# A change to a kernel

A Trainium2 kernel in Tile. Each change is traced through the code before it is run; then its result is given, and at the end why.

## The inputs

From the reference program:

~~~python
D_MODEL = 2048
BATCH = 1
SEQ = 256
DEPTH = 1
N_META = 16
EPS = 1e-6
M_HEADS = 4
M_WIDTH = D_MODEL // 2
M_HEAD_DIM = M_WIDTH // M_HEADS
M_GATES = 4 * M_HEADS
M_CHUNK = 64
M_CONV = 3
PAD_LOG_I = -30.0
D_HEADS = 8
D_V_DIM = (D_MODEL // 2) // D_HEADS
D_QK_DIM = D_V_DIM // 2
D_WIDTH = D_HEADS * D_V_DIM
D_QK_WIDTH = D_HEADS * 2 * D_QK_DIM
Q_BLOCK = 128
ROPE_THETA = 500000.0
ROPE_DIM = D_QK_DIM // 4
N_BRANCH = 2
IN_WIDTH = 4 * M_WIDTH + M_GATES + 2 * D_QK_WIDTH + D_WIDTH + N_BRANCH * D_MODEL
FFN_DIM = 11 * D_MODEL // 4
FFN_CONV = 3
kernel_name = "hybrid_mlstm_diffattn_gated_merge"
_first_inputs = setup_inputs
_narrow_inputs = setup_inputs
~~~

The reference program's inputs, by name, type and shape:

~~~text
x: float32 [1, 256, 2048]
meta_tokens: float32 [16, 2048]
norm1_g: float32 [1, 2048]
w_in: float32 [1, 2048, 11280]
mlstm_conv_w: float32 [1, 3, 2048]
mlstm_gate_bias: float32 [1, 16]
mlstm_norm_g: float32 [1, 1024]
lambda_q1: float32 [1, 64]
lambda_k1: float32 [1, 64]
lambda_q2: float32 [1, 64]
lambda_k2: float32 [1, 64]
diff_subln_g: float32 [1, 128]
w_branch_m: float32 [1, 1024, 2048]
w_branch_d: float32 [1, 1024, 2048]
w_out: float32 [1, 2048, 2048]
norm2_g: float32 [1, 2048]
w_up: float32 [1, 2048, 11264]
ffn_conv_w: float32 [1, 3, 11264]
w_down: float32 [1, 5632, 2048]
norm_f_g: float32 [2048]
~~~

## The kernel

This version passes the check below.

~~~python
from contextlib import ExitStack, contextmanager
from itertools import chain
import numpy as np
import concourse.bass as bass
import concourse.tile as tile
from concourse import mybir
from concourse._compat import with_exitstack
F32 = mybir.dt.float32
F32R = mybir.dt.float32r
AF = mybir.ActivationFunctionType
ALU = mybir.AluOpType
AX = mybir.AxisListType
PSUM = bass.MemoryType.PSUM
P = 128
D = 2048
SEQ = 256
NM = 16
L = SEQ + NM
EPS = 1e-6
LAM_INIT = 0.2
T0 = 14
NT = L - T0
FF = 5632
NEG = -1e30
ST = [(0, 16), (16, 128), (144, 128)]
C_ID, C_SEL, C_RC, C_RS, C_E = 0, 128, 640, 912, 1184
C_N = 1186
Q0, K0, V0, O0, G0 = 0, 1024, 2048, 3072, 4096
DQ0, DK0, DV0, GM0, GD0 = 4112, 5136, 6160, 7184, 9232
F0c, F1c, B2c, F2c, B0c, B1c, WN = 0, 260, 516, 774, 902, 904, 1034
def constants():
    c = np.zeros((P, C_N), np.float32)
    c[:, C_ID:C_ID + P] = np.eye(P)
    for i, first in enumerate((0, 8, 4, 12)):
        for h in range(4):
            c[[first + h, 16 + first + h], C_SEL + i * P + 32 * h] = 1.0
    inv = (500000.0 ** (-np.arange(0, 16, 2, dtype=np.float32) / np.float32(16))).astype(np.float32)
    ang = (np.arange(L, dtype=np.float32)[:, None] * inv[None, :]).astype(np.float32)
    cos, sin = np.cos(ang.astype(np.float64)).T, np.sin(ang.astype(np.float64)).T
    c[:, C_RC:C_RC + L] = 1.0
    for m in (0, 64):
        c[m:m + 8, C_RC:C_RC + L] = cos
        c[m + 8:m + 16, C_RC:C_RC + L] = cos
        c[m:m + 8, C_RS:C_RS + L] = -sin
        c[m + 8:m + 16, C_RS:C_RS + L] = sin
    c[0:16:2, C_E] = 1.0
    c[1:16:2, C_E + 1] = 1.0
    return c
@with_exitstack
def hybrid_layer(ctx, tc, x, meta, norm1_g, w_in, conv_w, gate_bias, mnorm_g, lq1, lk1, lq2, lk2,
                 subln_g, w_bm, w_bd, w_out, norm2_g, w_up, fconv_w, w_down, normf_g, cst, out):
    nc = tc.nc
    V, S, PE, G = nc.vector, nc.scalar, nc.tensor, nc.gpsimd
    x, w_in, conv_w, gate_bias, mnorm_g = x[0], w_in[0], conv_w[0], gate_bias[0], mnorm_g[0]
    norm1_g, norm2_g, subln_g = norm1_g[0], norm2_g[0], subln_g[0]
    w_bm, w_bd, w_out, w_up, fconv_w, w_down = w_bm[0], w_bd[0], w_out[0], w_up[0], fconv_w[0], w_down[0]
    out = out[0]
    const = ctx.enter_context(tc.tile_pool(name="const", bufs=1))
    units = ctx.enter_context(tc.tile_pool(name="units", bufs=48))
    wraw = ctx.enter_context(tc.tile_pool(name="wraw", bufs=6))
    wspl = ctx.enter_context(tc.tile_pool(name="wspl", bufs=4))
    vsm = ctx.enter_context(tc.tile_pool(name="vsm", bufs=2))
    tmp = ctx.enter_context(tc.tile_pool(name="tmp", bufs=8))
    tmp2 = ctx.enter_context(tc.tile_pool(name="tmp2", bufs=5))
    rbp = ctx.enter_context(tc.tile_pool(name="rbp", bufs=5))
    rbs = ctx.enter_context(tc.tile_pool(name="rbs", bufs=1))
    small = ctx.enter_context(tc.tile_pool(name="small", bufs=8))
    pacc = ctx.enter_context(tc.tile_pool(name="pacc", bufs=3, space=PSUM))
    pone = ctx.enter_context(tc.tile_pool(name="pone", bufs=1, space=PSUM))
    ptwo = ctx.enter_context(tc.tile_pool(name="ptwo", bufs=2, space=PSUM))
    def unit(shape, dtype=F32):
        return units.tile([P] + shape, dtype, tag="u", name="u")
    def pair(n):
        return unit([2, n], F32R), unit([2, n], F32R)
    def r1(n=NT, dtype=F32):
        return tmp.tile([P, n], dtype, tag="r1", name="r1")
    def t2(shape, dtype=F32):
        return tmp2.tile([P] + shape, dtype, tag="t2", name="t2")
    def sm(n):
        return small.tile([P, n], F32, tag=f"sm{n}", name=f"sm{n}")
    def acc():
        return pacc.tile([P, 512], F32, tag="acc", name="acc")
    def one():
        return pone.tile([P, 512], F32, tag="one", name="one")
    def two():
        return ptwo.tile([P, 2, 512], F32, tag="two", name="two")
    def low(out, src, hi):
        V.tensor_tensor(out=out, in0=src, in1=hi.bitcast(F32), op=ALU.subtract)
    @contextmanager
    def in_order():
        traced = nc.cur_bb.bb.instructions
        start, last = len(traced), {}
        yield
        for i in traced[start:]:
            if i.engine in last:
                behind(i, last[i.engine])
            last[i.engine] = i
    KIND = {AF.Exp: 0, AF.Ln: 0, AF.Silu: 1, AF.Sigmoid: 2}
    table, since = [None], []
    def behind(i, earlier):
        tc.add_manual_dep(i, earlier.name, mybir.DependencyInfo(
            mybir.DependencyClass.NoSync, mybir.DependencyReason.DATA), reason="in order")
    def activation(out, in_, func, **kw):
        k = KIND[func]
        if k != table[0]:
            before, since[:] = since[:], []
            table[0] = k
            if k == 0:
                first = S.preload_act_table_set("natural_log_exp_and_others").ins
                for i in before:
                    behind(first, i)
                before = [first]
                since.append(first)
            a = S.activation(out, in_, func, **kw)
            for j in before:
                behind(a.ins, j)
        else:
            a = S.activation(out, in_, func, **kw)
            behind(a.ins, since[0])
        since.append(a.ins)
        return a
    def split(hi, lo, src):
        S.copy(hi, src)
        low(lo, src, hi)
    def mul(o, a, b, eng=V):
        eng.tensor_tensor(out=o, in0=a, in1=b, op=ALU.mult)
    def add(o, a, b, eng=V):
        eng.tensor_tensor(out=o, in0=a, in1=b, op=ALU.add)
    def product(o, terms, first=True, last=True):
        ops = []
        for a, b in terms:
            ops += [(a[0], b[0])] + ([(a[0], b[1])] if len(b) > 1 else []) + ([(a[1], b[0])] if len(a) > 1 else [])
        for i, (p, q) in enumerate(ops):
            PE.matmul(o, p, q, start=first and i == 0, stop=last and i == len(ops) - 1)
    blocks = [(w_in, 16, Q0 + 256 * b, 256, 4) for b in range(1, 4)]
    blocks += [(w_in, 16, c0 + 256 * b, 256, 4) for c0 in (K0, V0, DQ0, DK0, DV0) for b in range(4)]
    blocks += [(w_in, 16, GM0 + 256 * b, 256, 4) for b in range(8)]
    blocks += [(w_in, 16, O0 + 256 * b, 256, 4) for b in range(4)]
    blocks += [(w_in, 16, GD0 + 256 * b, 256, 4) for b in range(8)]
    blocks += [(w, 8, 256 * b, 256, 4) for b in range(8) for w in (w_bm, w_bd)]
    blocks += [(w_out, 16, 256 * b, 256, 4) for b in range(8)]
    PARTS = [(0, 24, [(512 * n, 512) for n in range(4)]),
             (24, 20, [(512 * n, 512) for n in range(3)] + [(1536, 256), (1792, 256)])]
    for f0, nf, groups in PARTS:
        blocks += [(w_up, 16, c0 + P * f, 256, 4) for f in range(f0, f0 + nf, 2) for c0 in (0, FF)]
        blocks += [(w_down[P * f0:P * (f0 + nf)], nf, c0, n, 1024 // n) for c0, n in groups]
    QUERY0 = [(w_in, k, 4, Q0, 256) for k in range(0, 16, 4)]
    pieces = list(QUERY0)
    pieces += [(src, k, nk, c0, n) for src, kt, c0, n, nk in blocks for k in range(0, kt, nk)]
    KEEP = len(pieces) - 5
    raw, ready, used = [], [], [0]
    def load(upto):
        while len(raw) < min(upto, len(pieces)):
            src, k, nk, c0, n = pieces[len(raw)]
            r = wraw.tile([P, nk, n], F32, tag="raw", name="raw")
            nc.sync.dma_start(out=r, in_=src.rearrange("(k p) c -> p k c", p=P)[:, k:k + nk, c0:c0 + n])
            raw.append(r)
    def prepare(upto):
        while len(ready) < min(upto, len(pieces)):
            i = len(ready)
            load(i + 1)
            nk, n = pieces[i][2], pieces[i][4]
            if i < KEEP:
                hi = wspl.tile([P, nk, n], F32R, tag="hi", name="hi")
                lo = wspl.tile([P, nk, n], F32R, tag="lo", name="lo")
                split(hi, lo, raw[i])
                ready.append([(hi[:, k], lo[:, k]) for k in range(nk)])
            else:
                pairs = [pair(n) for _ in range(nk // 2)]
                for j, (hi, lo) in enumerate(pairs):
                    split(hi, lo, raw[i][:, 2 * j:2 * j + 2, :])
                ready.append([(hi[:, k], lo[:, k]) for hi, lo in pairs for k in range(2)])
            raw[i] = None
    def weights(ahead=3):
        i = used[0]
        used[0] += 1
        prepare(i + ahead)
        if ahead:
            load(i + 6)
        w, ready[i] = ready[i], None
        return w
    later = []
    def flush():
        todo, later[:] = later[:], []
        for f in todo:
            f()
    def gemm(src, kt, c0, ncols, xs, t0, nt, evac):
        nk = 1024 // ncols
        accs = [acc() for _ in range(ncols // P)]
        for k0 in range(0, kt, nk):
            assert pieces[used[0]] == (src, k0, nk, c0, ncols) or pieces[used[0]][1:] == (k0, nk, c0, ncols)
            w = weights()
            for ci, a in enumerate(accs):
                for k in range(k0, k0 + nk):
                    wk = [p[:, ci * P:(ci + 1) * P] for p in w[k - k0]]
                    xk = [p[:, k % 2, t0:t0 + nt] for p in xs[k // 2]]
                    product(a[:, :nt], [(wk, xk)], first=(k == 0), last=(k == kt - 1))
            flush()
            if k0 + nk == kt:
                for ci, a in enumerate(accs):
                    evac(ci, a[:, :nt])
            yield
    def run(g):
        for _ in g:
            pass
    def weave(front, back):
        for _ in front:
            next(back, None)
        run(back)
    table[0] = 0
    since.append(S.preload_act_table_set("natural_log_exp_and_others").ins)
    vec = lambda a: a.rearrange("(a b) -> a b", b=P)
    n1 = r1(P)
    nc.sync.dma_start(out=n1[0:16, :], in_=vec(norm1_g))
    xm = rbs.tile([P, D], F32, tag="w", name="xm")
    nc.sync.dma_start(out=xm[0:NM, :], in_=meta)
    graw = r1(256).rearrange("p (k c) -> p k c", k=16)
    nc.scalar.dma_start(out=graw, in_=w_in[:, G0:G0 + 16].rearrange("(k p) c -> p k c", p=P))
    xin = []
    for c in range(4):
        cols = slice(512 * c, 512 * (c + 1))
        xc = rbp.tile([P, 2, 512], F32, tag="rb", name="xc")
        nc.sync.dma_start(out=xc, in_=x.rearrange("(t p) c -> p t c", p=P)[:, :, cols])
        xin.append([xm[:, cols], xc[:, 0, :], xc[:, 1, :]])
        load(c + 1)
    ident = const.tile([P, P], F32, name="ident")
    G.memset(ident, 0.0)
    G.affine_select(out=ident, in_=ident, pattern=[[-1, P]], compare_op=ALU.not_equal, fill=1.0, base=0,
                    channel_multiplier=1)
    prm = r1(P)
    for k in range(3):
        nc.sync.dma_start(out=prm[16 * k:16 * k + 16, :], in_=vec(conv_w[k]))
    nc.sync.dma_start(out=prm[48:64, :], in_=vec(norm2_g))
    nc.sync.dma_start(out=prm[64:72, :], in_=vec(mnorm_g))
    nc.sync.dma_start(out=prm[72:73, :], in_=vec(subln_g))
    sel = t2([512])
    nc.sync.dma_start(out=sel[0:32], in_=cst[0:32, C_SEL:C_RC])
    rope = unit([2, L])
    nc.sync.dma_start(out=rope, in_=cst[:, C_RC:C_E].rearrange("p (a t) -> p a t", a=2))
    evod = const.tile([P, 2], F32, name="evod")
    nc.sync.dma_start(out=evod, in_=cst[:, C_E:C_N])
    gb = const.tile([P, 1], F32, name="gb")
    V.memset(gb, 0.0)
    nc.sync.dma_start(out=gb[0:16, :], in_=gate_bias.rearrange("(a b) -> a b", b=1))
    eps = const.tile([P, 1], F32, name="eps")
    V.memset(eps, EPS)
    onesr = const.tile([P, P], F32R, name="ones")
    V.memset(onesr.bitcast(F32), 1.0)
    ones = onesr.bitcast(F32)
    selr = const.tile([P, 224], F32R, name="selr")
    V.memset(selr.bitcast(F32), 0.0)
    V.memset(selr[:, 96:97].bitcast(F32), 1.0)
    def rsqrt(r, ss, n, work, bias=eps):
        a, t = work
        activation(r, ss, AF.Ln, bias=bias, scale=1.0 / n)
        activation(r, r, AF.Exp, scale=-0.5)
        V.tensor_scalar(out=a, in0=ss, scalar1=1.0 / n, scalar2=bias, op0=ALU.mult, op1=ALU.add)
        V.scalar_tensor_tensor(out=t, in0=r, scalar=-0.5, in1=r, op0=ALU.mult, op1=ALU.mult)
        mul(t, t, a)
        V.scalar_tensor_tensor(out=r, in0=t, scalar=1.5, in1=r, op0=ALU.add, op1=ALU.mult)
    n1gT = const.tile([P, 16], F32, name="n1gT")
    pt = one()
    PE.transpose(pt[:, 0:16], n1[0:16, :], ident[0:16, 0:16])
    V.tensor_copy(n1gT, pt[:, 0:16])
    us = [pair(L) for _ in range(8)]
    ssq = const.tile([P, 3, 4], F32, name="ssq")
    V.memset(ssq, 1.0)
    gq = [None, acc(), acc()]
    wg = unit([16, 32], F32R)
    rB = const.tile([P, L], F32, name="rB")
    def turn(f):
        pf = one() if f % 4 == 0 else acc() if f % 4 == 2 else two()[:, 0, :]
        for s, (t0, rows) in enumerate(ST):
            PE.transpose(pf[:, t0:t0 + rows], xin[f // 4][s][:rows, P * (f % 4):P * (f % 4 + 1)], ident[:rows, :rows])
        hi, lo = (u[:, f % 2, :] for u in us[f // 2])
        S.activation(hi, pf[:, 0:L], AF.Copy, scale=n1gT[:, f:f + 1])
        V.scalar_tensor_tensor(out=lo, in0=pf[:, 0:L], scalar=n1gT[:, f:f + 1], in1=hi.bitcast(F32),
                               op0=ALU.mult, op1=ALU.subtract)
    def square(eng, xt, so):
        sc = t2([512])[:xt.shape[0]]
        if eng is S:
            S.activation(sc, xt, AF.Square, accum_out=so)
        else:
            V.scalar_tensor_tensor(out=sc, in0=xt, scalar=1.0, in1=xt, op0=ALU.mult, op1=ALU.mult, accum_out=so)
    def squares(c):
        for s, eng in enumerate(SQ[c]):
            n = ST[s][1]
            square(eng, xin[c][s][:n, :], ssq[:n, s, c:c + 1])
    SQ = [(S, S, V), (V, S, V), (S, V, V), (V, S, V)]
    with in_order():
        turn(0)
        turn(1)
        prepare(1)
        turn(2)
        turn(3)
        for k in range(16):
            if k % 4 == 0:
                wq = weights(0)
            for ci in range(2):
                product(gq[1 + ci][:, :L], [([p[:, P * ci:P * (ci + 1)] for p in wq[k % 4]], [p[:, k % 2, :] for p in us[k // 2]])],
                        first=(k == 0), last=(k == 15))
            if k < 12:
                turn(k + 4)
            if k % 4 == 1:
                prepare(k // 4 + 2)
            if k in (2, 5, 8, 10):
                squares((2, 5, 8, 10).index(k))
            if k == 10:
                split(wg[:, :, 0:16], wg[:, :, 16:32], graw)
            if k == 11:
                st, ss = sm(3), sm(3)
                V.tensor_reduce(out=st, in_=ssq, axis=AX.X, op=ALU.add)
                rsqrt(ss, st, D, (sm(3), sm(3)))
                dg = [r1(P) for _ in range(3)]
                for s, (t0, rows) in enumerate(ST):
                    V.tensor_scalar(out=dg[s][:rows, :rows], in0=ident[:rows, :rows], scalar1=ss[:rows, s:s + 1],
                                    scalar2=None, op0=ALU.mult)
            if k in (12, 14):
                prepare(k // 2)
        gq[0] = two()[:, 0, :]
        product(gq[0][0:32, :L], [((wg[:, k],), [p[:, k % 2, :] for p in us[k // 2]]) for k in range(8)], last=False)
        pr = one()
        for s, (t0, rows) in enumerate(ST):
            PE.matmul(pr[:, t0:t0 + rows], ones[:rows, :], dg[s][:rows, :rows], start=True, stop=True)
        S.copy(rB, pr[:, 0:L])
        product(gq[0][0:32, :L], [((wg[:, k],), [p[:, k % 2, :] for p in us[k // 2]]) for k in range(8, 16)], first=False)
    prepare(8)
    rQ = rB[:, T0:L]
    pt = one()
    PE.transpose(pt[:, 0:73], prm[0:73, :], ident[0:73, 0:73])
    prmT = const.tile([P, 73], F32, name="prmT")
    V.tensor_copy(prmT, pt[:, 0:73])
    cw = lambda k, f: prmT[:, 16 * k + f:16 * k + f + 1]
    n2g, mng, slg = (lambda f: prmT[:, 48 + f:49 + f]), (lambda f: prmT[:, 64 + f:65 + f]), prmT[:, 72:73]
    slg8 = const.tile([P, 1], F32, name="slg8")
    V.tensor_scalar(out=slg8, in0=slg, scalar1=1.0 - LAM_INIT, scalar2=None, op0=ALU.mult)
    for i in range(2):
        mul(rope[:, i, :], rope[:, i, :], rB, G)
    qs, ks = [], []
    def conv_silu(dst, f, r, nt):
        hi, lo = pair(nt)
        dst.append((hi, lo))
        def evac(ci, a):
            j = f + ci
            u, c = r1(nt), r1(nt)
            mul(u, a, r)
            S.activation(c, u, AF.Copy, scale=cw(1, j))
            V.scalar_tensor_tensor(out=c[:, 1:nt], in0=u[:, 0:nt - 1], scalar=cw(0, j), in1=c[:, 1:nt],
                                   op0=ALU.mult, op1=ALU.add)
            V.scalar_tensor_tensor(out=c[:, 0:nt - 1], in0=u[:, 1:nt], scalar=cw(2, j), in1=c[:, 0:nt - 1],
                                   op0=ALU.mult, op1=ALU.add)
            activation(c, c, AF.Silu)
            split(hi[:, ci, :], lo[:, ci, :], c)
        return evac
    put = conv_silu(qs, 0, rQ, NT)
    for ci in range(2):
        put(ci, gq[1 + ci][:, T0:L])
    gsb = r1(L)
    mul(gsb[0:32], gq[0][0:32, 0:L], rB[0:32])
    S.activation(gsb[0:32], gsb[0:32], AF.Identity, bias=gb[0:32], scale=1.0)
    aT = const.tile([P, 2, 3, 4], F32, name="aT")
    m = unit([2, L])
    rows = rbp.tile([P, WN], F32, tag="rb", name="rows")
    def decay_terms():
        pli, plf = two(), two()
        for d in range(2):
            PE.matmul(pli[:, d, :L], sel[0:32, d * P:(d + 1) * P], gsb[0:32], start=True, stop=True)
            PE.matmul(plf[:, d, :L], sel[0:32, (2 + d) * P:(3 + d) * P], gsb[0:32], start=True, stop=True)
        li, lf, e, y, w = (unit([2, L]) for _ in range(5))
        S.copy(lf, plf[:, :, :L])
        S.copy(li, pli[:, :, :L])
        S.activation(e, lf, AF.Abs)
        activation(e, e, AF.Exp, scale=-1.0)
        yield
        V.tensor_scalar(out=y, in0=e, scalar1=1.0, scalar2=None, op0=ALU.add)
        V.tensor_scalar(out=w, in0=y, scalar1=1.0, scalar2=None, op0=ALU.subtract)
        V.tensor_tensor(out=e, in0=e, in1=w, op=ALU.subtract)
        activation(y, y, AF.Ln)
        activation(w, y, AF.Exp, scale=-1.0)
        yield
        mul(e, e, w)
        yield
        add(e, e, y)
        yield
        V.scalar_tensor_tensor(out=lf, in0=lf, scalar=0.0, in1=e, op0=ALU.min, op1=ALU.subtract)
        yield
        V.tensor_tensor_scan(out=m[:, 0, :], data0=lf[:, 0, :], data1=li[:, 0, :], initial=0.0, op0=ALU.add, op1=ALU.max)
        V.tensor_tensor_scan(out=m[:, 1, ::-1], data0=lf[:, 1, ::-1], data1=li[:, 1, ::-1], initial=0.0,
                             op0=ALU.add, op1=ALU.max)
        yield
        V.memset(rows[:, 258:260], 0.0)
        zero = unit([L])
        V.memset(zero, 0.0)
        acol = unit([2, L])
        for si, (s0, n) in enumerate(ST):
            cum = r1(L)
            V.tensor_tensor_scan(out=cum[:, s0:L], data0=lf[:, 0, s0:L], data1=zero[:, s0:L], initial=0.0,
                                 op0=ALU.add, op1=ALU.add)
            lo_t, at = max(s0, T0), (F0c, F1c, F2c)[si]
            V.tensor_tensor(out=rows[:, at:at + L - lo_t], in0=cum[:, lo_t:L], in1=m[:, 0, lo_t:L], op=ALU.subtract)
            V.tensor_tensor(out=acol[:, 0, s0:s0 + n], in0=li[:, 0, s0:s0 + n], in1=cum[:, s0:s0 + n], op=ALU.subtract)
            yield
            cum = r1(L)
            end, lo_c, at = s0 + n, min(s0, T0), (B0c, B1c, B2c)[si]
            rev = lambda a: a[:, lo_c:end][:, ::-1]
            V.tensor_tensor_scan(out=rev(cum), data0=rev(lf[:, 1, :]), data1=rev(zero), initial=0.0,
                                 op0=ALU.add, op1=ALU.add)
            V.tensor_tensor(out=rows[:, at:at + end - T0], in0=cum[:, T0:end], in1=m[:, 1, T0:end], op=ALU.subtract)
            V.tensor_tensor(out=acol[:, 1, s0:end], in0=li[:, 1, s0:end], in1=cum[:, s0:end], op=ALU.subtract)
            yield
        for d in range(2):
            pt = one()
            for si, (s0, n) in enumerate(ST):
                PE.transpose(pt[0:n, si * P:(si + 1) * P], acol[:, d, s0:s0 + n], ident)
            ptv = pt[:, 0:384].rearrange("p (s h q) -> p s h q", s=3, q=32)
            V.tensor_copy(aT[0:16, d, 0, :], ptv[0:16, 0, :, 0])
            V.tensor_copy(aT[:, d, 1:3, :], ptv[:, 1:3, :, 0])
            yield
    def keys():
        for b in range(4):
            yield from gemm(w_in, 16, K0 + 256 * b, 256, us, 0, L, conv_silu(ks, 8 + 2 * b, rB, L))
    def queries():
        for b in range(1, 4):
            yield from gemm(w_in, 16, Q0 + 256 * b, 256, us, T0, NT, conv_silu(qs, 2 * b, rQ, NT))
    weave(decay_terms(), chain(queries(), keys()))
    def values(c0, centred):
        v0 = [vsm.tile([P, 1024], F32R, tag="vsm", name="v0") for _ in range(2)]
        vs = []
        def put(b):
            v = pair(256)
            vs.append(([v0[0][0:16, 256 * b:256 * b + 256], v[0][:, 0, :], v[0][:, 1, :]],
                       [v0[1][0:16, 256 * b:256 * b + 256], v[1][:, 0, :], v[1][:, 1, :]]))
            vT = []
            def turn():
                pv = two()
                for ci in range(2):
                    for s in range(3):
                        s0 = ST[s][0]
                        PE.transpose(pv[:, ci, P * s:P * (s + 1)], vT[ci][:, s0:s0 + P], ident)
                pvs = pv[:, :, 0:384].rearrange("p c (s x) -> p s c x", s=3)
                if centred:
                    mu = sm(3)
                    V.tensor_reduce(out=mu, in_=pvs, axis=AX.XY, op=ALU.add)
                    V.tensor_scalar(out=mu, in0=mu, scalar1=-1.0 / 256, scalar2=None, op0=ALU.mult)
                for s in range(3):
                    n = ST[s][1]
                    ps = pvs[0:n, s]
                    hi, lo = (vs[b][i][s].rearrange("p (c x) -> p c x", c=2) for i in range(2))
                    if centred:
                        S.activation(hi, ps, AF.Identity, bias=mu[0:n, s:s + 1], scale=1.0)
                        V.scalar_tensor_tensor(out=lo, in0=ps, scalar=mu[0:n, s:s + 1], in1=hi.bitcast(F32),
                                               op0=ALU.add, op1=ALU.subtract)
                    else:
                        split(hi, lo, ps)
            def evac(ci, a):
                t = r1(L)
                vT.append(t)
                mul(t, a, rB)
                if ci == 1:
                    later.append(turn)
            return evac
        def all_():
            for b in range(4):
                yield from gemm(w_in, 16, c0 + 256 * b, 256, us, 0, L, put(b))
        return vs, all_()
    W, den = [], two()
    PARTS_W = [(F0c, 0, 0, 258), (F1c, 1, 2, 256), (F2c, 2, 130, 128)], [(B2c, 2, 0, 258), (B1c, 1, 0, 130), (B0c, 0, 0, 2)]
    def decays(h):
        FB = rbp.tile([P, WN], F32, tag="rb", name="FB")
        W.append(FB)
        G.partition_broadcast(FB, rows[32 * h:32 * h + 1, :])
        def mask(ap, n, base, cm):
            G.affine_select(out=ap, in_=ap, pattern=[[-cm, n]], compare_op=ALU.is_ge, fill=NEG, base=base,
                            channel_multiplier=cm)
        mask(FB[0:16, F0c:F0c + 2], 2, T0, -1)
        mask(FB[:, F1c:F1c + P], P, 0, -1)
        mask(FB[:, F2c:F2c + P], P, 0, -1)
        mask(FB[0:16, B0c:B0c + 2], 2, -T0, 1)
        mask(FB[:, B1c + 2:B1c + 130], P, 0, 1)
        mask(FB[:, B2c + 130:B2c + 258], P, 0, 1)
        for d, parts in enumerate(PARTS_W):
            for at, s, _, n in parts:
                ap = FB[0:ST[s][1], at:at + n]
                activation(ap, ap, AF.Exp, bias=aT[0:ST[s][1], d, s, h:h + 1], scale=1.0)
    def scores(h):
        FB = W[h]
        ps, p0 = two(), one()
        sc = [p0[:, 0:NT], ps[:, 0, 0:NT], ps[:, 1, 0:NT]]
        for s, (s0, n) in enumerate(ST):
            product(sc[s], [([t[:, c, s0:s0 + P] for t in ks[h]], [t[:, c, :] for t in qs[h]]) for c in range(2)])
        for parts in PARTS_W:
            for at, s, q, n in parts:
                r = ST[s][1]
                V.scalar_tensor_tensor(out=FB[0:r, at:at + n], in0=sc[s][0:r, q:q + n], scalar=1.0 / 16,
                                       in1=FB[0:r, at:at + n], op0=ALU.mult, op1=ALU.mult)
        hl = rbs.tile([P, 2, WN], F32R, tag="w", name="hl")
        hi, lo = hl[:, 0, :], hl[:, 1, :]
        split(hi, lo, FB)
        return hi, lo
    def sums(h, hl):
        for d, parts in enumerate(PARTS_W):
            for i, (at, s, q, n) in enumerate(parts):
                r = ST[s][1]
                product(den[:, d, q:q + n], [((selr[0:r, 96 - 32 * h:224 - 32 * h],), [t[0:r, at:at + n] for t in hl])],
                        first=(h == 0 and i == 0), last=(h == 3 and i == 2))
    en = unit([2, NT])
    def heads1():
        activation(en, m[:, :, T0:L], AF.Exp, scale=-1.0)
        decays(0)
        yield
        for h in range(4):
            if h < 3:
                decays(h + 1)
            hl = scores(h)
            yield
            yield
            yield
            sums(h, hl)
            yield
    vm, gen = values(V0, True)
    weave(heads1(), gen)
    hn = []
    def merged(h, rec):
        FB = W[h]
        rc = t2([2, NT])
        G.partition_broadcast(rc, rec[32 * h:32 * h + 1, :, :])
        for d, parts in enumerate(PARTS_W):
            for at, s, q, n in parts:
                r = ST[s][1]
                mul(FB[0:r, at:at + n], FB[0:r, at:at + n], rc[0:r, d, q:q + n], G)
        add(FB[0:16, F0c:F0c + 2], FB[0:16, F0c:F0c + 2], FB[0:16, B0c:B0c + 2])
        add(FB[:, F1c:F1c + P], FB[:, F1c:F1c + P], FB[:, B1c + 2:B1c + 130])
        V.tensor_copy(FB[:, F1c - 2:F1c], FB[:, B1c:B1c + 2])
        add(FB[:, B2c + 130:B2c + 258], FB[:, B2c + 130:B2c + 258], FB[:, F2c:F2c + P])
        hl = rbs.tile([P, 2, WN], F32R, tag="w", name="hl")
        hi, lo = hl[:, 0, :], hl[:, 1, :]
        split(hi[:, 0:774], lo[:, 0:774], FB[:, 0:774])
        return hi, lo
    def outputs(h, hl):
        num = two()
        for c in range(2):
            product(num[:, c, 0:NT], [([vm[h][i][s][:, P * c:P * (c + 1)] for i in range(2)],
                                       [t[0:ST[s][1], 258 * s:258 * s + 258] for t in hl]) for s in range(3)])
        sq, hi, lo = t2([2, NT]), t2([2, NT], F32R), t2([2, NT], F32R)
        S.activation(sq, num[:, :, 0:NT], AF.Square)
        S.copy(hi, sq)
        G.tensor_tensor(out=lo, in0=sq, in1=hi.bitcast(F32), op=ALU.subtract)
        return num, hi, lo
    def normed(h, num, hi, lo):
        var = one()[:, 0:NT]
        product(var, [((onesr,), (hi[:, c, :], lo[:, c, :])) for c in range(2)])
        r = r1()
        rsqrt(r, var, 256, (r1(), r1()))
        u = unit([2, NT])
        hn.append(u)
        for c in range(2):
            V.scalar_tensor_tensor(out=u[:, c, :], in0=num[:, c, 0:NT], scalar=mng(2 * h + c), in1=r,
                                   op0=ALU.mult, op1=ALU.mult)
    def heads2():
        rec = unit([2, NT])
        S.activation(rec, den[:, :, 0:NT], AF.Abs)
        V.tensor_tensor(out=rec, in0=rec, in1=en, op=ALU.max)
        V.reciprocal(rec, rec)
        hl = merged(0, rec)
        yield
        yield
        for h in range(4):
            o = outputs(h, hl)
            if h < 3:
                hl = merged(h + 1, rec)
            yield
            yield
            normed(h, *o)
            yield
            yield
    shuffle = [i + 8 if i < 8 else i - 8 if i < 16 else i for i in range(32)]
    dq, dk = [], []
    def roped(dst, c0, t0, nt):
        def put(b):
            u = unit([2, nt])
            hi, lo = pair(nt)
            dst.append((hi, lo))
            def evac(ci, a):
                S.copy(u[:, ci, :], a)
                if ci == 1:
                    table = lambda i: rope[:, i:i + 1, t0:t0 + nt].to_broadcast([P, 2, nt])
                    sw = unit([2, nt])
                    V.stream_shuffle(sw, u, shuffle)
                    mul(sw, sw, table(1), G)
                    mul(u, u, table(0))
                    add(u, u, sw)
                    split(hi, lo, u)
            return evac
        for b in range(4):
            yield from gemm(w_in, 16, c0 + 256 * b, 256, us, t0, nt, put(b))
    weave(heads2(), roped(dq, DQ0, T0, NT))
    run(roped(dk, DK0, 0, L))
    vd, gen = values(DV0, False)
    run(gen)
    lv = t2([4, 64])
    for i, v in enumerate((lq1, lq2, lk1, lk2)):
        nc.scalar.dma_start(out=lv[:, i, :], in_=v.to_broadcast([P, 64]))
    mul(lv[:, 0:2, :], lv[:, 0:2, :], lv[:, 2:4, :])
    le = sm(2)
    V.tensor_reduce(out=le, in_=lv[:, 0:2, :], axis=AX.X, op=ALU.add)
    activation(le, le, AF.Exp)
    lam = const.tile([P, 4], F32, name="lam")
    la, l_a, l_b, l_e = lam[:, 0:1], lam[:, 1:2], lam[:, 2:3], lam[:, 3:4]
    V.tensor_tensor(out=la, in0=le[:, 0:1], in1=le[:, 1:2], op=ALU.subtract)
    V.tensor_scalar(out=la, in0=la, scalar1=LAM_INIT, scalar2=None, op0=ALU.add)
    V.scalar_tensor_tensor(out=l_a, in0=la, scalar=-1.0, in1=la, op0=ALU.mult, op1=ALU.max)
    V.tensor_scalar(out=l_a, in0=l_a, scalar1=1.0, scalar2=None, op0=ALU.max)
    V.reciprocal(l_a, l_a)
    V.tensor_scalar(out=l_b, in0=la, scalar1=l_a, scalar2=-1.0, op0=ALU.mult, op1=ALU.mult)
    V.tensor_scalar(out=l_e, in0=l_a, scalar1=l_a, scalar2=EPS, op0=ALU.mult, op1=ALU.mult)
    def softmax(ps, nrow, nmap):
        p = t2([nmap, L])
        mx, su = sm(2), sm(2)
        V.tensor_reduce(out=mx[:nrow, :nmap], in_=ps, axis=AX.X, op=ALU.max)
        V.tensor_scalar(out=mx[:nrow, :nmap], in0=mx[:nrow, :nmap], scalar1=-0.125, scalar2=None, op0=ALU.mult)
        for i in range(nmap):
            activation(p[:nrow, i, :], ps[:, i, :], AF.Exp, bias=mx[:nrow, i:i + 1], scale=0.125,
                         accum_out=su[:nrow, i:i + 1])
        V.reciprocal(su[:nrow, :nmap], su[:nrow, :nmap])
        return p, su
    a15 = [const.tile([P, 3, 8, 2], F32R, name=f"a15{i}") for i in range(2)]
    def position15():
        qb = [r1(P, F32R) for _ in range(2)]
        for i in range(2):
            V.memset(qb[i].bitcast(F32), 0.0)
            for h in range(8):
                for m in range(2):
                    o, c = 64 * m, 16 * h + 2 * h + m
                    V.tensor_copy(qb[i][o:o + 64, c:c + 1], dq[h // 2][i][o:o + 64, h % 2, 1:2])
        ps = one()[0:16, 0:L]
        product(ps, [([t[:, 16 * h:16 * h + 16] for t in qb], [t[:, h % 2, :] for t in dk[h // 2]]) for h in range(8)])
        p, su = softmax(ps.unsqueeze(1), 16, 1)
        co = sm(1)
        V.tensor_scalar(out=co[:16], in0=evod[:16, 0:1], scalar1=l_a[:16], scalar2=None, op0=ALU.mult)
        V.scalar_tensor_tensor(out=co[:16], in0=evod[:16, 1:2], scalar=l_b[:16], in1=co[:16], op0=ALU.mult, op1=ALU.add)
        mul(co[:16], co[:16], su[:16, 0:1])
        V.tensor_scalar(out=p[:16, 0, :], in0=p[:16, 0, :], scalar1=co[:16], scalar2=None, op0=ALU.mult)
        yield
        pt = one()
        for s in range(3):
            PE.transpose(pt[:, 16 * s:16 * s + 16], p[0:16, 0, ST[s][0]:ST[s][0] + P], ident[0:16, 0:16])
        a = sm(24)
        av = a.rearrange("p (s h) -> p s h", s=3)
        V.tensor_reduce(out=av, in_=pt[:, 0:48].rearrange("p (s h m) -> p s h m", s=3, m=2), axis=AX.X, op=ALU.add)
        av = av.unsqueeze(3).to_broadcast([P, 3, 8, 2])
        split(a15[0], a15[1], av)
        yield
    bs = []
    def weigh(h, qt):
        ps = two()
        for p, q in ((0, 0), (0, 1), (1, 0)):
            for i in range(2):
                o = 64 * i
                PE.matmul(ps[:, i, 0:L], dq[h // 2][p][o:o + 64, h % 2, 2 + P * qt:2 + P * (qt + 1)],
                          dk[h // 2][q][o:o + 64, h % 2, :], start=(p, q) == (0, 0), stop=(p, q) == (1, 0))
        p, su = softmax(ps[:, :, 0:L], P, 2)
        mul(su, su, lam[:, 1:3])
        V.tensor_scalar(out=p[:, 1, :], in0=p[:, 1, :], scalar1=su[:, 1:2], scalar2=None, op0=ALU.mult)
        V.scalar_tensor_tensor(out=p[:, 0, :], in0=p[:, 0, :], scalar=su[:, 0:1], in1=p[:, 1, :],
                               op0=ALU.mult, op1=ALU.add)
        return p
    def turned(qt, p, pT):
        pt = one()
        for s in range(3):
            PE.transpose(pt[:, s * P:(s + 1) * P], p[:, 0, ST[s][0]:ST[s][0] + P], ident)
        at = 2 + P * qt
        split(pT[0][:, :, at:at + P], pT[1][:, :, at:at + P], pt[:, 0:384].rearrange("p (s c) -> p s c", s=3))
    def attended(h, pT):
        po = two()
        o = po[:, 0, 0:NT]
        c = slice(P * (h % 2), P * (h % 2 + 1))
        product(o, [([vd[h // 2][i][s][:, c] for i in range(2)], [t[0:ST[s][1], s, :] for t in pT]) for s in range(3)])
        sq, hi, lo = r1(), r1(NT, F32R), r1(NT, F32R)
        S.activation(sq, o, AF.Square)
        S.copy(hi, sq)
        G.tensor_tensor(out=lo, in0=sq, in1=hi.bitcast(F32), op=ALU.subtract)
        return po, hi, lo
    def subnormed(h, po, hi, lo):
        ms = po[:, 1, 0:NT]
        product(ms, [((onesr,), (hi, lo))])
        r, b = r1(), r1()
        rsqrt(r, ms, P, (r1(), r1()), l_e)
        V.scalar_tensor_tensor(out=b, in0=po[:, 0, 0:NT], scalar=slg8, in1=r, op0=ALU.mult, op1=ALU.mult)
        if h % 2 == 0:
            bs.append(pair(NT))
        split(*(t[:, h % 2, :] for t in bs[-1]), b)
    def heads3():
        yield from position15()
        p0 = weigh(0, 0)
        for h in range(8):
            p1 = weigh(h, 1)
            pT = [rbp.tile([P, 3, NT], F32R, tag="rb", name="pT") for _ in range(2)]
            for i in range(2):
                V.tensor_copy(pT[i][:, :, 0:2], a15[i][:, :, h, :])
            yield
            turned(0, p0, pT)
            yield
            turned(1, p1, pT)
            if h < 7:
                p0 = weigh(h + 1, 0)
            yield
            o = attended(h, pT)
            yield
            subnormed(h, *o)
    def gates(dst, c0):
        def put():
            g = unit([2, NT])
            dst.append(g)
            return lambda ci, a: mul(g[:, ci, :], a, rQ)
        for b in range(8):
            yield from gemm(w_in, 16, c0 + 256 * b, 256, us, T0, NT, put())
    gm, gd, as_ = [], [], []
    weave(heads3(), gates(gm, GM0))
    def out_gate(h):
        hi, lo = pair(NT)
        as_.append((hi, lo))
        def evac(ci, a):
            s = r1()
            mul(s, a, rQ)
            activation(s, s, AF.Sigmoid)
            mul(s, s, hn[h][:, ci, :])
            split(hi[:, ci, :], lo[:, ci, :], s)
        return evac
    for h in range(4):
        run(gemm(w_in, 16, O0 + 256 * h, 256, us, T0, NT, out_gate(h)))
    run(gates(gd, GD0))
    ms = []
    for b in range(8):
        parts = []
        for g in (gm[b], gd[b]):
            tc.keep_in_program_order(activation(g, g, AF.Sigmoid))
        hi, lo = pair(NT)
        ms.append((hi, lo))
        def one_(ci, a):
            t = r1()
            mul(t, a, gm[b][:, ci, :])
            parts.append(t)
        def both(ci, a):
            t = r1()
            mul(t, a, gd[b][:, ci, :])
            add(t, t, parts[ci])
            split(hi[:, ci, :], lo[:, ci, :], t)
        run(gemm(w_bm, 8, 256 * b, 256, as_, 0, NT, one_))
        run(gemm(w_bd, 8, 256 * b, 256, bs, 0, NT, both))
    hs = []
    hres = [[unit([512]) for _ in range(4)] for _ in range(2)]
    ssum = const.tile([P, NT], F32, name="ssum")
    for b in range(8):
        cols = slice(256 * b, 256 * (b + 1))
        xr = t2([2, 256])
        nc.scalar.dma_start(out=xr, in_=x.rearrange("(t p) c -> p t c", p=P)[:, :, cols])
        xm = r1(256)
        nc.scalar.dma_start(out=xm[0:2, :], in_=meta[T0:NM, cols])
        px = two()
        for ci in range(2):
            cc = slice(P * ci, P * (ci + 1))
            PE.transpose(px[:, ci, 0:2], xm[0:2, cc], ident[0:2, 0:2])
            for t in range(2):
                PE.transpose(px[:, ci, 2 + P * t:2 + P * (t + 1)], xr[:, t, cc], ident)
        xT = t2([2, NT])
        S.copy(xT, px[:, :, 0:NT])
        hi, lo = pair(NT)
        hs.append((hi, lo))
        hT = []
        def turn(b=b, hT=hT):
            ph = two()
            for ci in range(2):
                for t in range(2):
                    PE.transpose(ph[:, t, P * ci:P * (ci + 1)], hT[ci][:, 2 + P * t:2 + P * (t + 1)], ident)
            for t in range(2):
                S.copy(hres[t][b // 2][:, 256 * (b % 2):256 * (b % 2 + 1)], ph[:, t, 0:256])
        def evac(ci, a):
            j = 2 * b + ci
            h = r1()
            hT.append(h)
            add(h, a, xT[:, ci, :])
            S.activation(hi[:, ci, :], h, AF.Copy, scale=n2g(j))
            V.scalar_tensor_tensor(out=lo[:, ci, :], in0=h, scalar=n2g(j), in1=hi[:, ci, :].bitcast(F32),
                                   op0=ALU.mult, op1=ALU.subtract)
            if j == 0:
                S.activation(ssum, h, AF.Square)
            else:
                sq = r1()
                S.activation(sq, h, AF.Square)
                add(ssum, ssum, sq, G)
            if ci == 1:
                later.append(turn)
        run(gemm(w_out, 16, 256 * b, 256, ms, 0, NT, evac))
    r2 = const.tile([P, NT], F32, name="r2")
    def norm2():
        pr = one()[:, 0:NT]
        PE.matmul(pr, ones, ssum, start=True, stop=True)
        rsqrt(r2, pr, D, (r1(), r1()))
    later.append(norm2)
    fc = t2([3, P])
    nc.scalar.dma_start(out=fc[0:88], in_=fconv_w.rearrange("k (a b) -> a k b", b=P))
    fcT = const.tile([P, 3, 88], F32, name="fcT")
    pt = one()
    for k in range(3):
        PE.transpose(pt[:, 88 * k:88 * (k + 1)], fc[0:88, k, :], ident[0:88, 0:88])
    V.tensor_copy(fcT, pt[:, 0:264].rearrange("p (k f) -> p k f", k=3))
    gB = [rbp.tile([P, 1024], F32, tag="rb", name="gB") for _ in range(2)]
    for i in range(2):
        nc.scalar.dma_start(out=gB[i], in_=normf_g[1024 * i:1024 * (i + 1)].unsqueeze(0).to_broadcast([P, 1024]))
    def conv(a, f):
        u, z = r1(), r1(SEQ)
        mul(u, a, r2)
        S.activation(z, u[:, 2:NT], AF.Copy, scale=fcT[:, 1, f:f + 1])
        V.scalar_tensor_tensor(out=z, in0=u[:, 1:NT - 1], scalar=fcT[:, 0, f:f + 1], in1=z, op0=ALU.mult, op1=ALU.add)
        V.scalar_tensor_tensor(out=z[:, 0:SEQ - 1], in0=u[:, 3:NT], scalar=fcT[:, 2, f:f + 1], in1=z[:, 0:SEQ - 1],
                               op0=ALU.mult, op1=ALU.add)
        return z
    ssf = const.tile([P, 2, 5], F32, name="ssf")
    LATE = 256
    def finish(t):
        s, r = sm(1), sm(1)
        V.tensor_reduce(out=s, in_=ssf[:, t, :], axis=AX.X, op=ALU.add)
        rsqrt(r, s, D, (sm(1), sm(1)))
        for n in range(4):
            hv = hres[t][n]
            if n % 2:
                S.activation(hv[:, 0:512 - LATE * (n == 3)], hv[:, 0:512 - LATE * (n == 3)], AF.Copy, scale=r)
            else:
                V.tensor_scalar(out=hv, in0=hv, scalar1=r, scalar2=None, op0=ALU.mult)
            if n == 3:
                V.scalar_tensor_tensor(out=hv[:, 512 - LATE:512], in0=hv[:, 512 - LATE:512], scalar=r,
                                       in1=gB[1][:, 1024 - LATE:1024], op0=ALU.mult, op1=ALU.mult)
            nc.sync.dma_start(out=out[P * t:P * (t + 1), 512 * n:512 * (n + 1)], in_=hv)
    for f0, nf, groups in PARTS:
        final = f0 + nf == 44
        acts = []
        for f in range(f0, f0 + nf, 2):
            zs = []
            hi, lo = pair(SEQ)
            acts.append((hi, lo))
            def gate(ci, a):
                z = conv(a, f + ci)
                activation(z, z, AF.Silu)
                zs.append(z)
            def value(ci, a):
                z = conv(a, 44 + f + ci)
                mul(z, z, zs[ci])
                split(hi[:, ci, :], lo[:, ci, :], z)
            run(gemm(w_up, 16, P * f, 256, hs, 0, NT, gate))
            run(gemm(w_up, 16, FF + P * f, 256, hs, 0, NT, value))
        for g, (c0, n) in enumerate(groups):
            accs = [acc() for _ in range(2)]
            def down(t, j, w):
                product(accs[t][:, 0:n], [([p[:, j % 2, P * t:P * (t + 1)] for p in acts[j // 2]], w)],
                        first=(j == 0), last=(j == nf - 1))
            def evac(t):
                hv = hres[t][c0 // 512][:, c0 % 512:c0 % 512 + n]
                add(hv, accs[t][:, 0:n], hv)
                if final:
                    sq = t2([512])[:, 0:n]
                    S.activation(sq, hv, AF.Square, accum_out=ssf[:, t, g:g + 1])
                    if g < len(groups) - 1:
                        mul(hv, hv, gB[c0 // 1024][:, c0 % 1024:c0 % 1024 + n])
            if final and g == len(groups) - 1:
                kept = []
                for j in range(0, nf, 4):
                    kept += weights()
                    for i in range(j, j + 4):
                        down(0, i, kept[i])
                evac(0)
                finish(0)
                for j in range(nf):
                    down(1, j, kept[j])
                evac(1)
                finish(1)
            else:
                for j in range(0, nf, 1024 // n):
                    for i, w in enumerate(weights()):
                        for t in range(2):
                            down(t, j + i, w)
                for t in range(2):
                    evac(t)
_INS = ["x", "meta_tokens", "norm1_g", "w_in", "mlstm_conv_w", "mlstm_gate_bias", "mlstm_norm_g", "lambda_q1",
        "lambda_k1", "lambda_q2", "lambda_k2", "diff_subln_g", "w_branch_m", "w_branch_d", "w_out", "norm2_g",
        "w_up", "ffn_conv_w", "w_down", "norm_f_g"]
def kernel(**inputs):
    import concourse.bacc as _bacc
    import concourse.tile as _tile
    from concourse import mybir as _mybir
    from concourse.bass_utils import run_bass_kernel_spmd as _run
    nc = _bacc.Bacc("TRN2", target_bir_lowering=False, num_devices=1, dynamic_dma_scratch_size=1024)
    arrays, args = {}, []
    for name, a in [*((n, inputs[n]) for n in _INS), ("constants", constants())]:
        a = np.ascontiguousarray(a)
        arrays[f"in_{name}_dram"] = a
        args.append(nc.dram_tensor(f"in_{name}_dram", a.shape, _mybir.dt.from_np(a.dtype), kind="ExternalInput").ap())
    args.append(nc.dram_tensor("out_dram", (1, SEQ, D), F32, kind="ExternalOutput").ap())
    with _tile.TileContext(nc, schedule_with_timeline_sim=True) as tc:
        hybrid_layer(tc, *args)
    r = _run(nc, [arrays], core_ids=[0])
    return r.results[0]["out_dram"]
~~~

## The check

Each version is built for the chip and then run in the instruction-level simulator with its race detector on. The run must end, and the outputs must be finite and agree with the reference within bounds. A version can fail by a data race, a semaphore race, a deadlock, NaN or inf, wrong values, a read of memory that it has not written, or a refusal by the build. The simulator fills memory that was never written with NaN and refuses most reads of bytes that still belong to an earlier tile. Tile gives a tile its slot at its first write; tiles of one tag take their slots in the order in which the code first writes them, while other ready work may be reordered; a deadlock over slots is found when the kernel is built. The race detector takes semaphore waits and drains, with what follows from them, as order. Queue order serves between TensorE's matmuls and transposes, except in the row-tile case below; on another engine it does not order a compute instruction's write after an earlier compute instruction's read, whatever the distance. It also counts as data races, when nothing orders them, two engines on one PSUM bank and 32-partition quadrant, reads included; two matmuls from different row tiles of one tiling mode into one bank and quadrant; and two Pool instructions in which different Q7 cores both read or both write the same 16 partitions, the cores being counted from each operand's start partition. A wait on an engine's compute instruction covers its earlier compute instructions. Most reads of SBUF or PSUM bytes last written under another tensor's name are refused, padding included.

## Change 1, to the kernel above

~~~diff
--- before.py
+++ after.py
@@ -520,14 +520,21 @@
     vm, gen = values(V0, True)
     weave(heads1(), gen)
     hn = []
-    def merged(h, rec):
+    rowr = unit([4, P], F32R)
+    G.memset(rowr.bitcast(F32), 0.0)
+    for h in range(4):
+        G.memset(rowr[32 * h:32 * h + 1, h, :].bitcast(F32), 1.0)
+    def spread(h, rec):
+        rc = two()
+        for d in range(2):
+            product(rc[:, d, 0:NT], [((rowr[:, h, :],), [t[:, d, :] for t in rec])])
+        return rc
+    def merged(h, rc):
         FB = W[h]
-        rc = t2([2, NT])
-        G.partition_broadcast(rc, rec[32 * h:32 * h + 1, :, :])
-        for d, parts in enumerate(PARTS_W):
-            for at, s, q, n in parts:
-                r = ST[s][1]
-                mul(FB[0:r, at:at + n], FB[0:r, at:at + n], rc[0:r, d, q:q + n], G)
+        F01 = FB[:, F0c:F0c + 516].rearrange("p (s q) -> p s q", s=2)
+        mul(F01, F01, rc[:, 0:1, 0:NT].to_broadcast([P, 2, NT]))
+        for at, d, q, n in ((B1c, 1, 0, 130), (B0c, 1, 0, 2), (F2c, 0, 130, 128), (B2c, 1, 0, 258)):
+            mul(FB[:, at:at + n], FB[:, at:at + n], rc[:, d, q:q + n])
         add(FB[0:16, F0c:F0c + 2], FB[0:16, F0c:F0c + 2], FB[0:16, B0c:B0c + 2])
         add(FB[:, F1c:F1c + P], FB[:, F1c:F1c + P], FB[:, B1c + 2:B1c + 130])
         V.tensor_copy(FB[:, F1c - 2:F1c], FB[:, B1c:B1c + 2])
@@ -561,16 +568,21 @@
         S.activation(rec, den[:, :, 0:NT], AF.Abs)
         V.tensor_tensor(out=rec, in0=rec, in1=en, op=ALU.max)
         V.reciprocal(rec, rec)
-        hl = merged(0, rec)
+        rhl = pair(NT)
+        split(*rhl, rec)
+        yield
+        hl = merged(0, spread(0, rhl))
         yield
         yield
         for h in range(4):
+            if h < 3:
+                rc = spread(h + 1, rhl)
             o = outputs(h, hl)
+            yield
             if h < 3:
-                hl = merged(h + 1, rec)
-            yield
-            yield
+                hl = merged(h + 1, rc)
             normed(h, *o)
+            yield
             yield
             yield
     shuffle = [i + 8 if i < 8 else i - 8 if i < 16 else i for i in range(32)]
~~~

### Trace

1. The diff, hunk by hunk.
 - New tile `rowr = unit([4, P], F32R)`: pool tag "u", zeroed by Pool, then four one-row Pool memsets of 1.0 at partitions 0, 32, 64, 96.
 - New `spread(h, rec)`: a tile of tag "two" (two PSUM banks), two matmuls per bank.
 - `merged(h, rc)`: the "t2" tile, the `partition_broadcast` and six Pool multiplies go; five VectorE multiplies reading PSUM come in.
 - `heads2`: `rhl = pair(NT)` (two more "u" tiles) with `split`; an extra yield; `spread(h + 1)` before `outputs(h)`; `merged(h + 1)` after one yield, before `normed(h)`.

2. Does `spread` deliver row 32h to every partition? `rowr[:, h, :]` is K=128 by M=128, with ones only in row 32h, so output partition p, column q is the sum over k of `rowr[k,h,p]*rec[k,q]`, which is `rec[32h,q]`. `product` gets a one-element left side and two right sides, giving (row, hi) with start and (row, lo) with stop. The sum hi+lo restores `rec` nearly to fp32. Each `d` has its own bank: 258 fp32 is 1032 bytes of 2048. The Trainium skill on PSUM says the first matmul's flag clears one bank, so d=1 does not disturb d=0.

3. Zero times NaN or inf would spoil the sum, so are the other 124 rows of `rec` finite? `den` is written on 128 partitions through `selr` windows: 128 columns with a single one, at output row 32h, so other rows are 0. For those rows `sel` gives li = 0 and raw lf = 0; e = 1, y = 2, lf = -ln 2. The scan takes max(state - 0.69, 0) from 0, so m = 0 and `en` = 1. Then max(0, 1) = 1 and the reciprocal is 1. For live rows, `en` = exp(-m) keeps the divisor positive, and the earlier kernel already used these rows. Nothing unwritten enters: `rec`, hi and lo are full [P, 2, 258] writes.

4. Does the new multiply reach bytes of `FB` that nobody wrote? The broadcast fills columns 0 to 1033 from `rows`: 0-257 (F0), 258-259 (memset 0), 260-515 (F1), 516-773 (B2), 774-901 (F2), 902-903 (B0), 904-1033 (B1). All 1034 columns are written on 128 partitions. Partitions 16 to 127 of F0 and B0 hold unexponentiated finite sums; these are now scaled, but `outputs` takes only `t[0:16, 0:258]` for s=0.

5. Do the column maps match `PARTS_W`? `F01` is columns 0-515 as 2 by 258. For s=0, column q meets query q, as F0 wants. For s=1, column 258+q meets query q; column 260 meets q=2, which is F1's entry. Columns 258-259 are zero and are overwritten by the copy from B1c afterwards. The loop gives B1c q 0-129, B0c q 0-1, F2c q 130-257, B2c q 0-257, with d = 1, 1, 0, 1. Each region is scaled exactly once.

6. Are the new operands legal? Each `mul` defaults to V and has one SBUF input and one PSUM input, output SBUF fp32. The Trainium skill on PSUM allows VectorE at most one tensor input from PSUM, which holds here. The zero-step middle dimension has the form already used for `rope`. Output and in0 are the same pattern, so in-place is elementwise. `rowr` is memset through `bitcast(F32)` as `selr` is, and `rhl` is rounded by `split`; both matmul operands are F32R. Pool writes SBUF only.

7. Can the "two" pool (bufs=2) lock up? `den` holds one slot until `S.activation(rec, den...)`, which precedes the first new yield. The first `gemm` step of `roped` then flushes the pending `turn`; its `pv` is read out inside it. Next is rc0, finished by `merged(0)`.
 Trip h=0: rc1, then num0; with rc0 done, two are live. `merged(1)` ends rc1 and `normed(0)` ends num0.
 Trip h=1: rc2, num1, ended by `merged(2)` and `normed(1)`.
 Trip h=3: no spread; num3 only.
 At each first write, at most one other tile is still needed by later code, so every wait points to earlier code. The `roped` stream takes no "two" tile. No cycle.

8. Can the 48 "u" slots run out? After `heads1`, `qs` and `ks` (16) are dead. Live at worst in the weave: us 16, rope 1, vm 8, rowr 1, rhl 2, hn 4, dq 8, u and sw 2, which is 42; `rec` dies after the `split` and the last reads before it, and adding `en` and `rec` early still stays below 48 as hn and dq are then empty. `rowr` is 2048 bytes against the slot's 2176, so the slot does not grow.

9. Tag "w" has one buffer. `hl` for h+1 is first written in `merged(h+1)`, after `outputs(h)` made its last reads of the older one. The gap of one yield does not change that order. `rc` in trip h=3 is stale but unread.

10. Do the Pool memsets of `rowr` race? The zero memset writes partitions 32-47 with the third core, counted from start 0; the ones memset starts at partition 32, so its row falls to the first core, counted from that start. These are different cores writing the same bytes: program order alone is not enough. The overlap is on one tile, so it is a recorded write-after-write dependency from which Tile generates its semaphores. The printed code has no critical section that suppresses them. The four ones memsets touch disjoint partitions and need no mutual order. Whether the own-engine wait is emitted is the one point that rests on Tile's generation rather than on a printed line.

11. Bank sharing: `rc` is written by PE and read by V only; `num` is a separate tile with separate banks, read by S and V as before. S, V and PE accesses to one tile are tracked per bank. On V, the FB multiplies, adds and the copy are overlapping accesses of one tile and carry the same tracked dependencies as the existing adds. Removing the Pool multiplies removes only their waits with them.

12. Weighing: values, shapes, slots and initialisation all close. The riskiest new access is `G.memset(rowr[32 * h:32 * h + 1, h, :].bitcast(F32), 1.0)` over the zeroed tile; it closes on Tile's tracking of the preceding `G.memset(rowr.bitcast(F32), 0.0)`. Were that wait missing, a data race would come first. The forecast is that the version passes.

Verdict before the run: it passes the check (chance of passing: 80 in 100).

### Result

The version passed the check. It also gave the right result on a Trainium2 chip.

## Why change 1 passed

A near version was refused by the build:

~~~text
ValueError: Not enough space for pool "small" with 1.5 kb per partition, max_allocated=0 in MemoryType.SB. There was 0.15625 kb per partition left
  Pool allocated at kernel.py:67
  line 911, in kernel: hybrid_layer(tc, *args)
~~~

From that version to this one:

~~~diff
--- before.py
+++ after.py
@@ -251,8 +251,4 @@
     V.memset(selr.bitcast(F32), 0.0)
     V.memset(selr[:, 96:97].bitcast(F32), 1.0)
-    rowr = const.tile([P, 4, P], F32R, name="rowr")
-    G.memset(rowr.bitcast(F32), 0.0)
-    for h in range(4):
-        G.memset(rowr[32 * h:32 * h + 1, h, :].bitcast(F32), 1.0)
     def rsqrt(r, ss, n, work, bias=eps):
         a, t = work
@@ -525,4 +521,8 @@
     weave(heads1(), gen)
     hn = []
+    rowr = unit([4, P], F32R)
+    G.memset(rowr.bitcast(F32), 0.0)
+    for h in range(4):
+        G.memset(rowr[32 * h:32 * h + 1, h, :].bitcast(F32), 1.0)
     def spread(h, rec):
         rc = two()
~~~

The easiest place to break was SBUF space for the new row-selector tile. `rowr` is 4 × 128 fp32, 2048 bytes (2 KiB) per partition.

The near version wrote `rowr = const.tile([P, 4, P], F32R, name="rowr")`, adding 2 KiB to a one-buffer pool that lives for the whole kernel. The build then refused pool "small", which needs 1.5 kb, with 0.15625 kb left. Without those 2 KiB, 2.15625 kb would be left, so "small" fits with 0.65625 kb over.

This version writes `rowr = unit([4, P], F32R)`. It takes one of the 48 "u" slots, already sized by `[2, L]` fp32 at 2176 bytes, so the pool does not grow; about 42 slots are live in the `heads2` weave. The rule is from the code and the message: a new tile in an existing tag costs nothing if it fits the slot and a slot is free.

The rest holds too. `rec` is finite in all 128 rows, each new multiply has one PSUM input, and at each "two" tile's first write at most one other is still needed by later code.

The trace in hindsight. The forecast was right. Step 8 decided it: "2048 bytes against the slot's 2176, so the slot does not grow" is the fact the near version's refusal turns on, though step 12 ranked the Pool memsets as riskier. Recounts agree: 42 live slots, 1034 columns of `FB`, 258 × 4 = 1032 bytes per bank, five multiplies for six. Step 10 left open whether the ones memsets wait for the zero memset on other Q7 cores, resting on Tile's generation; the passing run with the race detector settles it for the checker, and the chip gave the right result in its run.

To carry over. When a change adds a constant tile to a kernel with nearly full SBUF, compare its bytes per partition with the room left, and check whether an existing tag has a large enough slot free at that point of the code.
